# A change to a kernel

A Trainium2 kernel in Tile. Each change is traced through the code before it is run; then its result is given, and at the end why.

## The inputs

From the reference program:

~~~python
D_MODEL = 1024
BATCH = 1
SEQ = 256
DEPTH = 2
N_MIXERS = 2
N_POOL_LAYERS = (DEPTH + 1) // 2
N_DN_LAYERS = DEPTH // 2
RMS_EPS = 1e-6
POOL_WINDOWS = (2, 4, 8, 16)
POOL_GROUPS = len(POOL_WINDOWS)
POOL_GROUP_DIM = D_MODEL // POOL_GROUPS
DN_HEAD_DIM = 128
DN_HEADS = D_MODEL // DN_HEAD_DIM
DN_KEY_DIM = DN_HEADS * DN_HEAD_DIM
DN_CONV = 4
DN_CHUNK = 64
DN_IN_DIM = 4 * DN_KEY_DIM + 2 * DN_HEADS
DENSE_FF = 2816
N_EXPERTS = 8
TOP_K = 2
EXPERT_FF = 3584
DEPTH_2 = 1
MEM_LEN = 256
HD = 64
SB_HEADS = 8
FOX_HEADS = 8
MEM_HEADS = 4
MEM_HD = 128
D_SB = SB_HEADS * HD
D_FOX = FOX_HEADS * HD
D_MEM = MEM_HEADS * MEM_HD
N_BRANCH = 3
D_FF = 4 * D_MODEL
BLOCK_Q = 128
EPS = 1e-6
NEG_INF = -1e30
SPLITS = (D_SB, D_SB, D_SB, D_FOX, D_FOX, D_FOX, FOX_HEADS, D_MEM, N_BRANCH * D_MODEL)
D_IN = sum(SPLITS)
_drawn_inputs = setup_inputs
def setup_inputs(seed=0):
    out = dict(first_inputs(seed))
    for name, value in second_inputs(seed + 1).items():
        if name != "x":
            out[name + "_2"] = value
    return out
def setup_inputs(seed=0):
    import zlib
    import numpy as np
    out = dict(_drawn_inputs(seed))
    spreads = {}
    factors = {'g_mix_norm_2': 5.423,
     'g_mem_norm_2': 8.0,
     'g_fox_q_2': 8.0,
     'g_fox_k_2': 8.0,
     'g_mem_q_2': 8.0,
     'g_mem_k_2': 8.0,
     'g_mlp_norm_2': 9.36}
    for name, (base, spread) in spreads.items():
        noise = np.random.default_rng([zlib.crc32(name.encode()), seed]).standard_normal(out[name].shape)
        drawn = base * np.exp(spread * noise) if base else spread * noise
        out[name] = __import__('jax').numpy.asarray(drawn.astype(out[name].dtype))
    for name, factor in factors.items():
        out[name] = (out[name] * factor).astype(out[name].dtype)
    return out
~~~

## The kernel

This version passes the check below. Parts that the changes do not touch are left out, as marked.

~~~python
import math
from contextlib import ExitStack, contextmanager, nullcontext
import numpy as np
import concourse.bass as bass
import concourse.tile as tile
from concourse import mybir
from concourse._compat import with_exitstack
F32 = mybir.dt.float32
F32R = mybir.dt.float32r
BF16 = mybir.dt.bfloat16
I32 = mybir.dt.int32
AF = mybir.ActivationFunctionType
OP = mybir.AluOpType
AX = mybir.AxisListType
PSUM = bass.MemoryType.PSUM
D = 1024
NT = 256
KD = D // 128
FF0 = 2816
FF1 = 4096
NE = 8
FE = 3584
FFC = (1024, 1024, 1024, 512)
# ... lines 24 to 29 stand in the diff
NEG = -1.0e30
HD = 64
OFF_SBQ, OFF_SBK, OFF_SBV = 0, 512, 1024
OFF_FQ, OFF_FK, OFF_FV = 1536, 2048, 2560
OFF_FL, OFF_MQ, OFF_GT = 3072, 3080, 3592
def tblk(name, c0, k=KD, w=128):
    return (name, "t", c0, k, w)
def nrow(name, r0, c0, w, k=1):
    return (name, "n", r0, c0, w, k)
def ffn_units(pairs, up_units, down):
    out = []
    for i in range(pairs + 1):
        if i < pairs:
            out += up_units(i)
        if i:
            out += [nrow(down, 2 * (i - 1) + r, 0, D) for r in range(2)]
    return out
def plan_first():
    u = [nrow("pool_w_in", k, 0, D) for k in range(KD)]
    u += [("pool_w_group", "g", g) for g in range(4)]
# ... lines 50 to 57 stand in the diff
    for p in range(4):
        for part in range(2, 4):
            u += [tblk("dn_w_in", part * 1024 + (2 * p + r) * 128) for r in range(2)]
    u += [nrow("dn_w_out", k, 0, D) for k in range(KD)]
    return u
def plan_moe():
# ... lines 64 to 72 stand in the diff
    return u + last
def plan_second():
    w = "w_in_2"
    u = [tblk(w, OFF_FL, KD, 8)]
    def nat(c0):
        return [nrow(w, j, c0, 512, 2) for j in range(0, KD, 2)]
# ... lines 79 to 87 left out
    for c0 in (OFF_FQ, OFF_FK, OFF_FV, OFF_MQ):
        u += nat(c0)
# ... lines 90 to 92 left out
    u += [nrow("w_out_2", k, 0, D) for k in range(KD)]
# ... lines 94 to 100 left out
    if kind == "n":
        return u[4] * u[5]
    if kind == "g":
        return 512
    return u[5]
def pack_tiles(units, cap, first=()):
# ... lines 107 to 113 stand in the diff
        n += c
    tiles.append((cur, n))
    return tiles
def lay_unit(inp, u):
    w = inp[u[0]][0]
    kind = u[1]
    if kind == "t":
        _, _, c0, k, n = u
        return w[:k * 128, c0:c0 + n].reshape(k, 128, n).transpose(1, 0, 2).reshape(128, k * n)
    if kind == "n":
        _, _, r0, c0, n, k = u
        return w[r0 * 128:(r0 + k) * 128, c0:c0 + n].reshape(k, 128, n).transpose(1, 0, 2).reshape(128, k * n)
    if kind == "g":
        return w[u[2]].reshape(2, 128, 256).transpose(1, 0, 2).reshape(128, 512)
    _, _, e, r, c0, n = u
    return w[e, r * 128:(r + 1) * 128, c0:c0 + n]
def lay_stream(inp, units, cap, first=()):
    tiles = pack_tiles(units, cap, first)
    out = np.empty(128 * sum(n for _, n in tiles), np.float32)
    o = 0
    for us, n in tiles:
        blk = out[o:o + 128 * n].reshape(128, n)
        c = 0
        for u in us:
            m = unit_cols(u)
            blk[:, c:c + m] = lay_unit(inp, u)
# ... lines 140 to 142 left out
def const_cols():
    p = np.arange(128)[:, None]
    f = np.arange(128)[None, :]
    parts = {}
    parts["ident"] = (p == f)
    parts["tri"] = (p <= f)
    parts["tris"] = (p < f)
    parts["low"] = (p >= f)
    parts["ones"] = np.ones((128, 128))
    parts["ones2"] = (p // 64 == f // 64)
    parts["negi"] = np.where(p <= f, 0.0, NEG)
    parts["negs"] = np.where(p < f, 0.0, NEG)
    parts["negc"] = np.where(p >= f, 0.0, NEG)
    parts["iota"] = f + 0 * p
    for s in (1, 2, 4, 8, 16, 32, 64):
        parts["lv%d" % s] = ((p // s) == (f // s) + 1) & ((p // (2 * s)) == (f // (2 * s)))
    parts["m1t"] = ((f // 1) == (p // 1) + 1) & ((p // 2) == (f // 2))
    parts["lt8"] = np.broadcast_to((np.arange(8)[None, :] < np.arange(8)[:, None]).reshape(1, 64), (128, 64))
    icnt = np.zeros((128, 8))
    for g, w in enumerate((2, 4, 8, 16)):
        for t in range(2):
            icnt[:, t * 4 + g] = 1.0 / np.minimum(np.arange(t * 128, t * 128 + 128) + 1, w)
    parts["icnt"] = icnt
    return {k: np.ascontiguousarray(v, dtype=np.float32) for k, v in parts.items()}
def slot_const():
    f = np.broadcast_to(np.arange(128), (128, 128))
    quad = np.arange(128)[:, None] // 32 == np.arange(4)
    return np.concatenate([f % 64, 64 + f % 32, quad], axis=1).astype(np.float32)
def band_const():
    s = np.arange(128)[:, None]
    t = np.arange(256)[None, :]
    out = np.zeros((128, 4, 2, 256), np.float32)
    for g, w in enumerate((2, 4, 8, 16)):
        cnt = np.minimum(t + 1, w)
# ... lines 177 to 179 left out
    return out.reshape(128, 2048)
def small_cols(inp):
    parts = {}
    parts["conv"] = inp["dn_conv_w"][0].reshape(4, 24, 128).transpose(2, 1, 0).reshape(128, 96)
    parts["ng"] = inp["dn_norm_g"][0].reshape(128, 1)
    fq = inp["g_fox_q_2"][0]
    fk = inp["g_fox_k_2"][0]
    parts["fqg"] = np.concatenate([fq, fq]).reshape(128, 1)
# ... lines 188 to 199 stand in the diff
                     inp["final_norm_g"], inp["pool_scale"][0], inp["g_mem_norm_2"][0],
                     inp["g_mix_norm_2"][0], inp["g_mlp_norm_2"][0]])
# ... lines 202 to 208 stand in the diff
        "band": band_const(),
        "slots": slot_const(),
        "w_first": lay_stream(inp, plan_first(), RAW_D),
        "w_moe": lay_stream(inp, plan_moe(), RAW_M),
        "w_second": lay_stream(inp, plan_second(), RAW_D),
    }
CH = [(r, c) for r in range(2) for c in range(2)]
def cs(c):
    return slice(c * 128, (c + 1) * 128)
class Stream:
    def __init__(self, kb, units, src, cap, first=(), spare=()):
        self.kb, self.src, self.cap = kb, src, cap
        self.raw = None
        self.tiles = pack_tiles(units, cap, first)
        self.units = units
        self.where = []
        for i, (us, n) in enumerate(self.tiles):
            c = 0
            for u in us:
                self.where.append((i, c))
                c += unit_cols(u)
        self.offs = [0]
        for _, n in self.tiles:
            self.offs.append(self.offs[-1] + n)
        self.loaded = {}
        self.next_load = 0
        self.i = 0
        self.spare = spare
    def pool(self, i):
        return self.raw[i % len(self.raw)] if isinstance(self.raw, list) else self.raw
    def load(self, pieces=1):
        i = self.next_load
        if i >= len(self.tiles):
            return
        n = self.tiles[i][1]
        r = self.pool(i).tile([128, self.cap], F32, name="raw")
        step = n // pieces
        for c in range(0, n, step):
            ap = bass.AP(tensor=self.src.tensor, offset=self.src.offset + self.offs[i] * 128 + c,
                         ap=[[n, 128], [1, step]])
            self.kb.nc.sync.dma_start(r[:, c:c + step], ap)
        self.loaded[i] = r
        self.next_load += 1
    def plain(self, expect=None):
        u = self.units[self.i]
        assert expect is None or u[0] == expect, (u, expect)
        t, c = self.where[self.i]
        self.i += 1
        while self.next_load <= t:
            self.load()
        return self.loaded[t][:, c:c + unit_cols(u)]
    def nxt(self, expect=None):
        nc = self.kb.nc
        n = unit_cols(self.units[self.i])
        raw = self.plain(expect)
        hi = self.kb.wsp.tile([128, 1024], F32R, name="whi")
        lo = self.kb.wsp.tile([128, 1024], F32R, name="wlo")
        eng = nc.gpsimd if self.i in self.spare else nc.vector
        with self.kb.held():
            nc.scalar.copy(hi[:, :n], raw)
# ... lines 269 to 276 stand in the diff
        spots = self.tags.setdefault(tag or name, [])
        if len(spots) < bufs:
            spots.append(self.end)
            self.end += n
            assert self.end <= RAW_M
        else:
            spots.append(spots.pop(0))
        a = self.t[:, spots[-1]:spots[-1] + n]
        if dtype != F32:
            a = a.bitcast(dtype)
        if len(shape) == 3:
            a = a.rearrange("p (a b) -> p a b", a=shape[1])
        return a
class KB:
    def __init__(self, ctx, tc, I, out):
        self.ctx, self.tc, self.I, self.out = ctx, tc, I, out
# ... lines 293 to 298 stand in the diff
        nc, I = self.nc, self.I
        enter, pool = self.ctx.enter_context, self.pool
        self.cp = enter(pool("consts"))
        self.hp = enter(pool("hres"))
        self.gp = enter(pool("gp"))
        self.sp = enter(pool("small", 2))
        self.rxs = ExitStack()
        self.rx = self.rxs.enter_context(pool("rx", 4, side="right"))
        self.wsps = ExitStack()
        self.wsp = self.wsps.enter_context(pool("wsp", wsp, side="right"))
        self.h = self.hp.tile([128, 2, D], F32, name="h")
        x = I["x"].rearrange("(c p) d -> p c d", p=128)
        for c in range(2):
            nc.sync.dma_start(self.h[:, c], x[:, c])
        self.g0 = self.row(0)
# ... lines 314 to 316 left out
        nc.sync.dma_start(ct[:, :128], I["cst"][:, :128])
        self.C = {}
# ... lines 319 to 322 left out
        m = sum(w for _, w in SMALL_COLS)
        st = self.cp.tile([128, m], F32, name="smallc")
# ... lines 325 to 328 left out
        slots = self.cp.tile([128, 260], F32, name="slots")
        self.C["iotas"], self.C["quad"] = slots[:, :256], slots[:, 256:]
        self.st = Stream(self, plan_first(), I["w_first"], RAW_D)
        self.stm = Stream(self, plan_moe(), I["w_moe"], RAW_M)
        self.st2 = Stream(self, plan_second(), I["w_second"], RAW_D, spare=SPARE_2)
        def rest():
            nc.sync.dma_start(ct[:, 128:], I["cst"][:, 128:])
            nc.sync.dma_start(st, I["small"])
            nc.sync.dma_start(slots, I["slots"])
        self.rest = rest
    def start(self):
        self.st.load(self.st.tiles[0][1] // 1024)
        self.hsum(self.h, 0)
        self.hsum(self.h, 1)
    def row(self, i):
        g = self.gp.tile([128, D], F32, name="grow", bufs=2)
        r = self.I["rows"]
        self.nc.sync.dma_start(g, bass.AP(tensor=r.tensor, offset=r.offset + i * D, ap=[[0, 128], [1, D]]))
        return g
    def mm3(self, out, l, r, first, last):
        mm = self.nc.tensor.matmul
        mm(out, l[0], r[0], start=first, stop=False)
        mm(out, l[0], r[1], start=False, stop=False)
        mm(out, l[1], r[0], start=False, stop=last)
    def split_ps(self, hi, lo, ps):
        self.last_hi = self.nc.scalar.copy(hi, ps)
# ... lines 355 to 357 left out
    def first(self, ins, others):
# ... lines 359 to 363 left out
        return self.tc.high_priority(offset=n) if n else nullcontext()
# ... lines 365 to 373 left out
    def behind(self, last=None):
        hi, lo = last or (self.last_hi, self.last_lo)
        with self.tc.issue_after(hi.ins), self.tc.issue_after(lo.ins):
            yield
# ... lines 378 to 384 left out
        for _ in range(3):
# ... lines 386 to 396 left out
        for _ in range(3):
# ... lines 398 to 411 left out
        t = self.sp.tile([128, 1], F32, name="st")
        self.sts[c] = self.nc.vector.scalar_tensor_tensor(t, s[:, 0:1], EPS, s[:, 1:2], op0=OP.add, op1=OP.add)
        (self.r if r is None else r)[c] = self.rsqrt1(t, "r%d" % c)
    def norm_t(self, h, g, pool, ps, dst=None, name="xn", tname="xT", tag="pt", r=None, tpool=None, prio=1000,
               late=(), tight=False):
        nc = self.nc
        r = r or self.r
        los = []
        xn = dst or pool.tile([128, 2, D], F32, name=name)
        hi = (tpool or pool).tile([128, KD, NT], F32R, name=tname + "h")
        lo = (tpool or pool).tile([128, KD, NT], F32R, name=tname + "l")
        for c in range(2):
            with self.soon(prio):
                for q in range(2):
                    sl = slice(q * 512, (q + 1) * 512)
                    self.last_xn = nc.vector.scalar_tensor_tensor(xn[:, c, sl], h[:, c, sl], r[c], g[:, sl],
                                                                  op0=OP.mult, op1=OP.mult)
                    if late and c == 0 and q == 1:
                        self.first(self.last_xn, late)
                    p = ps.tile([128, 4, 128], F32, name=tag)
                    for j in range(4):
                        nc.tensor.transpose(p[:, j], xn[:, c, (4 * q + j) * 128:(4 * q + j + 1) * 128], self.C["ident"])
                    if tight and c == 1 and q == 1:
                        self.first(self.last_xn, los)
                    self.split_ps(hi[:, 4 * q:4 * q + 4, c * 128:(c + 1) * 128],
                                  lo[:, 4 * q:4 * q + 4, c * 128:(c + 1) * 128], p)
                    if c == 0:
                        los.append(self.last_lo)
        return xn, (hi, lo)
    def lin_t(self, st, xT, out, name, k=KD):
# ... lines 442 to 452 left out
    def small_n(self, st, xT, name, n, pool, ps, tag="pt"):
# ... lines 454 to 462 left out
        for c in range(2):
            nc.tensor.transpose(p[:, c], t[:, cs(c)], self.C["ident"][:n, :n])
        return p
    def lin_n(self, st, xT, acc, name, k=KD, group=4):
        for j in range(0, k, group):
            ws = [st.nxt(name) for _ in range(group)]
            xs = [(xT[0][:, j + i], xT[1][:, j + i]) for i in range(group)]
            self.rows_acc(ws, xs, acc, j == 0, j + group == k)
    def acc_tiles(self, ps):
        return [[ps.tile([128, 512], F32, name="acc%d%d" % (c, n)) for n in range(2)] for c in range(2)]
    def add_acc(self, acc):
        self.late = []
        for c in range(2):
            with self.soon(1000):
                for n in range(2):
                    s = self.h[:, c, n * 512:(n + 1) * 512]
                    ins = self.nc.vector.tensor_tensor(s, acc[c][n], s, op=OP.add)
# ... lines 480 to 482 left out
    def pool_layer(self, st):
        nc, tc, I = self.nc, self.tc, self.I
        with self.pool("pl", 1) as pl, self.pool("plps", 4, space=PSUM) as ps, \
                self.pool("placc", 1, space=PSUM) as pa:
            xn, xT = self.norm_t(self.h, self.g0, pl, ps)
            acc = self.acc_tiles(pa)
            self.lin_n(st, xT, acc, "pool_w_in")
            self.rest()
            band = pl.tile([128, 4, 2, NT], F32, name="band")
            nc.sync.dma_start(band, I["band"].rearrange("p (g s t) -> p g s t", g=4, s=2))
            bandr = pl.tile([128, 4, 2, NT], F32R, name="bandr")
            nc.scalar.copy(bandr, band)
            room = Slab(self.rx)
            uh = room.tile([128, 2, D], F32R, name="uh")
            ul = room.tile([128, 2, D], F32R, name="ul")
            for c in range(2):
                for n in range(2):
                    s = slice(n * 512, (n + 1) * 512)
                    self.split_ps(uh[:, c, s], ul[:, c, s], acc[c][n])
            mh = pl.tile([128, KD, NT], F32R, name="mh", tag="xTh")
            ml = pl.tile([128, KD, NT], F32R, name="ml", tag="xTl")
            for b in range(0, KD, 2):
                p = ps.tile([128, 2, NT], F32, name="pt")
                for r in range(2):
                    ch = slice((b + r) * 128, (b + r + 1) * 128)
                    gi = b // 2
                    for i, (u, s) in enumerate(((uh, 0), (ul, 0), (uh, 1), (ul, 1))):
                        nc.tensor.matmul(p[:, r], u[:, s, ch], bandr[:, gi, s], start=i == 0, stop=i == 3)
                self.split_ps(mh[:, b:b + 2], ml[:, b:b + 2], p)
            sc = self.row(5)
            icnt = self.C["icnt"]
            wg = [st.nxt("pool_w_group") for _ in range(4)]
            for c in range(2):
                for q in range(2):
                    p = ps.tile([128, 2, NT], F32, name="pt")
# ... lines 518 to 523 left out
                                     k == 0, k == 1)
                    y = pl.tile([128, 2, NT], F32, name="ysc", bufs=2)
                    for r in range(2):
                        gi = 2 * q + r
                        nc.vector.scalar_tensor_tensor(y[:, r], p[:, r], icnt[:, c * 4 + gi:c * 4 + gi + 1],
                                                       sc[:, gi * 256:(gi + 1) * 256], op0=OP.mult, op1=OP.mult)
# ... lines 530 to 536 stand in the diff
            sq = self.last_sq
            late = () if gate else self.late
            _, xT = self.norm_t(self.h, self.row(row), pl, ps, late=late, tight=not gate)
            self.hold(sq, self.last_xn, 2)
            acc = self.acc_tiles(pa)
            prev = None
            def block(name):
                p = ps.tile([128, 2, NT], F32, name="pt")
                for r in range(2):
                    self.lin_t(st, xT, p[:, r], name)
# ... lines 547 to 555 stand in the diff
                        pg = block(gate)
                        nc.scalar.activation(t, pg, AF.Silu)
                        pu = block(up)
                        nc.vector.tensor_tensor(t, pu, t, op=OP.mult)
                    else:
                        pu = block(up)
                        nc.scalar.activation(t, pu, AF.Relu)
# ... lines 563 to 566 left out
                    cur = (th, tl)
                if prev:
                    ws = [st.nxt(down) for _ in range(2)]
                    self.rows_acc(ws, [(prev[0][:, r], prev[1][:, r]) for r in range(2)], acc, i == 1, i == pairs)
                prev = cur
            if not last:
                self.add_acc(acc)
                return
            o = self.out.rearrange("(c p) d -> p c d", p=128)
            for c in range(2):
                for n in range(2):
                    sl = slice(n * 512, (n + 1) * 512)
                    nc.vector.tensor_tensor(self.h[:, c, sl], acc[c][n], self.h[:, c, sl], op=OP.add)
                    (nc.sync, nc.scalar)[n].dma_start(o[:, c, sl], self.h[:, c, sl])
    def deltanet(self, st):
        tc = self.tc
        with self.pool("dn", 1) as pl, self.pool("dnps", 2, space=PSUM) as pa, \
                self.pool("dnpm", 1, space=PSUM) as pm:
# ... lines 585 to 591 stand in the diff
        nc, C = self.nc, self.C
        mm = nc.tensor.matmul
        V = nc.vector
        p = self.small_n(st, xT, "dn_w_in", 16, pl, pm, tag="pm3")
        beta = pl.tile([128, 2, 8], F32, name="beta")
        a = pl.tile([128, 2, 8], F32, name="ain")
        V.tensor_tensor(a, p[:, :, 8:16], C["dtb"][:, None, :].to_broadcast([128, 2, 8]), op=OP.add)
# ... lines 599 to 606 left out
        nc.scalar.activation(al, C["alog"], AF.Exp)
        V.scalar_tensor_tensor(gd, gd, -1.0, al[:, None, :].to_broadcast([128, 2, 8]), op0=OP.mult, op1=OP.mult)
# ... lines 609 to 611 left out
        nc.scalar.copy(gc, p)
# ... lines 613 to 622 left out
    def dn_core(self, st, xT, dec, pl, wk, pa, pm):
        nc, C = self.nc, self.C
# ... lines 625 to 627 left out
        def proj(part, hp):
            ps = pa.tile([128, 2, NT], F32, name="pt")
# ... lines 630 to 643 left out
        def normed(part, hp, y):
            p = pm.tile([128, 4, 128], F32, name="pn", bufs=2)
            for i, (r, c) in enumerate(CH):
                nc.tensor.transpose(p[:, i], y[:, r, cs(c)], C["ident"])
# ... lines 648 to 655 left out
            V.tensor_tensor(n, p, rs[:, :, None].to_broadcast([128, 4, 128]), op=OP.mult)
            p = pm.tile([128, 2, NT], F32, name="pn", bufs=2)
            for i, (r, c) in enumerate(CH):
                nc.tensor.transpose(p[:, r, cs(c)], n[:, i], C["ident"])
# ... lines 660 to 668 left out
        for room in (qk2, kq, vs):
# ... lines 670 to 676 left out
            p = pm.tile([128, 4, 128], F32, name="pn", bufs=2)
# ... lines 678 to 700 left out
        for _ in range(3):
            self.stm.load()
        oT = (pl.tile([128, KD, NT], F32R, name="oTh", tag="xTh"), pl.tile([128, KD, NT], F32R, name="oTl", tag="xTl"))
        acc = [[pm.tile([128, 512], F32, name="pn", bufs=2) for n in range(2)],
# ... lines 705 to 707 left out
            p = pa.tile([128, 4, 128], F32, name="pt")
            for i in range(4):
                nc.tensor.transpose(p[:, i], o[:, i], C["ident"])
# ... lines 711 to 732 left out
    def dn_solve(self, hp, qT, kT, wk, pm, beta, dt):
        nc, C = self.nc, self.C
# ... lines 735 to 742 left out
        solve, _, kq, _ = self.rooms
# ... lines 744 to 752 left out
        T = solve.tile([128, 4, 64], F32, name="tinv", bufs=2)
        W = wk.tile([128, 4, 128], F32, name="winv", bufs=4)
        V.tensor_tensor(W, N, b4(C["m1t"]), op=OP.mult)
        V.tensor_tensor(W, b4(C["ident"]), W, op=OP.subtract)
# ... lines 757 to 763 left out
                nc.tensor.transpose(p[:, i], W[:, i], C["ident"])
# ... lines 765 to 779 left out
        nc, C = self.nc, self.C
# ... lines 781 to 786 left out
            nc.tensor.transpose(p[:, i], vT[:, r, cs(c)], C["ident"])
# ... lines 788 to 834 left out
    def route(self, pl, rp, ps):
        nc, tc, C, V = self.nc, self.tc, self.C, self.nc.vector
        st = self.st
# ... lines 838 to 843 left out
        hT = rp.tile([128, KD, NT], F32, name="hgT")
        hg = rp.tile([128, 2, D], F32, name="hg")
        self.hn = pl.tile([128, 2, D], F32, name="hn")
        lg = pl.tile([128, 2, NE], F32, name="lg")
        for c in range(2):
            for q in range(2):
                sl = slice(q * 512, (q + 1) * 512)
                ins = V.tensor_tensor(hg[:, c, sl], self.h[:, c, sl], g[:, sl], op=OP.mult)
                if c == 0 and q == 1:
                    self.first(ins, self.late + [self.sts[0]])
                p = ps.tile([128, 4, 128], F32, name="pt")
                for j in range(4):
                    nc.tensor.transpose(p[:, j], hg[:, c, (4 * q + j) * 128:(4 * q + j + 1) * 128], C["ident"])
                copied = nc.scalar.copy(hT[:, 4 * q:4 * q + 4, cs(c)], p)
            if c == 0:
                self.first(copied, [self.sqs[1, 0], self.sqs[1, 1]])
# ... lines 860 to 863 left out
            p = ps.tile([128, NE], F32, name="pt")
            for k in range(KD):
                mm(p, hT[:, k, cs(c)], C["rw"][:, k * NE:(k + 1) * NE], start=k == 0, stop=k == KD - 1)
            V.scalar_tensor_tensor(lg[:, c], p, self.r[c], C["rb"], op0=OP.mult, op1=OP.add)
            V.tensor_scalar(self.hn[:, c], hg[:, c], self.r[c], None, op0=OP.mult)
        self.hs = [rp.tile([128, 2, D], F32R, name=n, tag=t) for n, t in (("hnh", "hgT"), ("hnl", "hg"))]
        for c in range(2):
            nc.scalar.copy(self.hs[0][:, c], self.hn[:, c])
            V.tensor_tensor(self.hs[1][:, c], self.hn[:, c], self.hs[0][:, c].bitcast(F32), op=OP.subtract)
        rank = rp.tile([128, 2, NE], F32, name="rank")
        gt = rp.tile([128, 2, NE, NE], F32, name="gt")
        eq = rp.tile([128, 2, NE, NE], F32, name="eq")
        lb = lg[:, :, None, :].to_broadcast([128, 2, NE, NE])
        l1 = lg[:, :, :, None].to_broadcast([128, 2, NE, NE])
        V.tensor_tensor(gt, lb, l1, op=OP.is_gt)
        V.tensor_tensor(eq, lb, l1, op=OP.is_equal)
        V.tensor_tensor(eq, eq, C["lt8"].rearrange("p (a b) -> p a b", a=NE)[:, None].to_broadcast([128, 2, NE, NE]),
# ... lines 881 to 884 left out
        far = rp.tile([128, 2, NE], F32, name="far")
        selb = rp.tile([128, 2, NE], BF16, name="selb")
        V.tensor_scalar(selb, rank, 2.0, None, op0=OP.is_lt)
        V.tensor_scalar(far, rank, 2.0, 1024.0, op0=OP.is_ge, op1=OP.mult)
        p = ps.tile([128, 3, NE], F32, name="pt")
# ... lines 890 to 898 left out
        m = rp.tile([128, 2], F32, name="mx")
        V.tensor_reduce(m, lg, axis=AX.X, op=OP.max)
        V.tensor_tensor(lg, lg, m[:, :, None].to_broadcast([128, 2, NE]), op=OP.subtract)
        nc.scalar.activation(lg, lg, AF.Exp)
        self.gates = pl.tile([128, 2, NE], F32, name="gates")
        self.weigh = lg, pl.tile([128, 2], F32, name="sg")
    def gate(self):
        V = self.nc.vector
        lg, m = self.weigh
        V.tensor_tensor(lg, lg, self.sel, op=OP.mult)
# ... lines 909 to 932 stand in the diff
        self.xg = pl.tile([128, KD, NE, 96], F32, name="xg")
        for b in range(2):
            es = slice(4 * b, 4 * b + 4)
            oh = rp.tile([128, 2, 4, 96], F32R, name="oh")
            for c in range(2):
                ins = V.tensor_tensor(oh[:, c], C["iota"][:, None, :96].to_broadcast([128, 4, 96]),
                                      self.pos[:, c, es][:, :, None].to_broadcast([128, 4, 96]), op=OP.is_equal)
            if b == 0:
                with self.tc.issue_after(ins.ins):
                    self.gate()
            for k in range(KD):
                p = ps.tile([128, 4, 96], F32, name="pt")
                for c in range(2):
                    for x in self.hs:
                        mm(p, x[:, c, k * 128:(k + 1) * 128], oh[:, c],
                           start=c == 0 and x is self.hs[0], stop=c == 1 and x is self.hs[1])
                if k % 2:
                    V.tensor_copy(self.xg[:, k, es], p)
                else:
                    nc.scalar.copy(self.xg[:, k, es], p)
# ... lines 953 to 959 left out
    def spread(self, e, wk, pt):
        nc, C, V = self.nc, self.C, self.nc.vector
        og = wk.tile([128, 2, 256], F32, name="og", bufs=1)
# ... lines 963 to 965 left out
        p = pt.tile([128, 2, 2, 128], F32, name="pt")
        for r in range(2):
            for t in range(2):
                nc.tensor.transpose(p[:, r, t], og[:, t, r * 128:(r + 1) * 128], C["ident"])
        first = wk.tile([128, 2, 128], F32, name="og1")
        nc.scalar.copy(first, p[:, 0])
        more = wk.tile([128, 4, 2, 128], F32, name="og2", bufs=1)
        for n in range(4):
            nc.scalar.activation(more[:, n], p[:, 1], AF.Copy, scale=C["quad"][:, n:n + 1])
        return first, more
    def experts(self, raws):
        with self.pool("mogu", 1, space=PSUM) as pg, self.pool("most", 3, space=PSUM) as pt, \
                self.pool("mody", 1, space=PSUM) as pd:
            with self.pool("mow", 2) as wk, self.tc.manual_schedule(engines={mybir.EngineType.PE}):
                self.expert_loop(wk, pg, pt, pd)
            raws.close()
            self.rxs.close()
    def expert_loop(self, wk, pg, pt, pd):
        nc, C, V = self.nc, self.C, self.nc.vector
        mm = nc.tensor.matmul
        st = self.stm
        self.pins[2] = 0
        spreads = {}
        gx = pg.tile([128, 2, 256], F32, name="gx")
# ... lines 990 to 993 left out
        chunks = [(e, c) for e in range(NE) for c in range(len(FFC))]
        acc = {}
# ... lines 996 to 1002 left out
        def extra(r, xg, ws, w, ks=range(KD)):
            for k in ks:
                for q in range(4):
                    mm(gx[q * 32:(q + 1) * 32, r, :w], xg[:, k, 64:96], ws[k][:, q * w:(q + 1) * w],
                       start=k == 0, stop=k == KD - 1, skip_group_check=True)
        def both(r, p, xg, ws, w):
# ... lines 1009 to 1011 left out
            n = RAW_M // w
            for k in range(0, KD, n):
                ks = range(k, min(KD, k + n))
                main(p, xg, ws, w // 2, ks)
                with self.tc.If(count[e] > 64):
                    extra(r, xg, ws, w // 4, ks)
        def extra_down(hTx, ws, c):
            n = len(ws) // 4
            for f, w in enumerate(ws):
                g, j = divmod(f, n)
                for q in range(4):
                    mm(dx[q * 32:(q + 1) * 32], hTx[:, j, g * 32:(g + 1) * 32], w[:, q * 256:(q + 1) * 256],
                       start=c == 0 and f == 0, stop=c == len(FFC) - 1 and f == len(ws) - 1, skip_group_check=True)
        for e in range(NE):
            count[e] = nc.values_load(self.counts[0:1, e:e + 1], engines=(mybir.EngineType.PE,), min_val=0, max_val=NT)
        def scatter(e):
            first, more = spreads.pop(e)
            y, yx = ys.pop(e)
            for t in range(2):
                ps = [pt.tile([128, 512], F32, name="pt") for _ in range(2)]
                for n in range(2):
                    mm(ps[n], first[n * 64:(n + 1) * 64, t], y[n * 64:(n + 1) * 64], start=True, stop=True)
                with self.tc.If(count[e] > 64):
                    for n in range(4):
                        mm(ps[n // 2][:, (n % 2) * 256:(n % 2 + 1) * 256], more[:, n, t], yx,
                           start=False, stop=True, skip_group_check=True)
                for n in range(2):
                    hs = self.h[:, t, n * 512:(n + 1) * 512]
                    self.late = [V.tensor_tensor(hs, ps[n], hs, op=OP.add)]
        ys = {}
        for i in range(len(chunks) + 1):
            cur = None
            if i < len(chunks):
# ... lines 1045 to 1050 stand in the diff
                hid = wk.tile([128, 512], F32, name="hid")
                nc.scalar.activation(hid[:, :w // 2], p[:, :w // 2], AF.Silu)
                if ys:
                    scatter(e0)
                if c == 2:
                    spreads[e] = self.spread(e, wk, pt)
                wu = [st.plain("moe_w_up") for _ in range(KD)]
                p = pg.tile([128, 512], F32, name="pu")
                both(1, p, xg, wu, w)
                V.tensor_tensor(hid[:, :w // 2], p[:, :w // 2], hid[:, :w // 2], op=OP.mult)
                if e:
# ... lines 1062 to 1072 stand in the diff
                    acc[e0] = pd.tile([128, 512], F32, name="dacc")
                wd = [st.plain("moe_w_down") for _ in range(FFC[c0] // 128)]
                for f, wf in enumerate(wd):
                    s, j = divmod(f, len(wd) // 2)
# ... lines 1077 to 1082 stand in the diff
                    nc.tensor.transpose(p[:, j], hid[:, j * 128:(j + 1) * 128], C["ident"])
                cur_hT = wk.tile([128, 4, 128], F32, name="hT")
                nc.scalar.copy(cur_hT[:, :w // 256], p[:, :w // 256])
                with self.tc.If(count[e] > 64):
                    for j in range(w // 512):
                        nc.tensor.transpose(tx[:, j], hidx[:, j * 128:(j + 1) * 128], C["ident"])
                    if c:
                        extra_down(hTx, wd, c0)
                cur_hTx = wk.tile([128, 2, 128], F32, name="hTx")
                V.tensor_copy(cur_hTx[:, :w // 512], tx[:, :w // 512])
                cur = (e, c, cur_hT, cur_hTx)
            if prev and c0 == len(FFC) - 1:
                with self.tc.If(count[e0] > 64):
                    extra_down(hTx, wd, c0)
                y = wk.tile([128, 512], F32, name="y", bufs=1)
                nc.scalar.copy(y, acc.pop(e0))
# ... lines 1099 to 1101 left out
            prev = cur
        scatter(NE - 1)
    def block2(self, st):
        nc, V = self.nc, self.nc.vector
        with self.pool("b2", 1) as pl, ExitStack() as first:
            px = first.enter_context(self.pool("b2x", 1))
            with self.pool("b2ps", 3, space=PSUM) as pa, self.pool("b2pm", 1, space=PSUM) as pm:
                xT, finish = self.entry(px, pl, pa)
                lf, nF = self.forget(st, xT, pl, pm)
                q, k, v = self.qkv(pl)
                for b in range(4):
                    p = self.pair_t(st, xT, "w_in_2", pa)
                    nc.scalar.activation(q[:, b], p[:, 0], AF.Copy, scale=0.125)
                    nc.scalar.copy(k[:, b], p[:, 1])
                    if b == 1:
                        finish()
                self.nat(st, xT, pa, v)
                first.close()
                with self.pool("b2w", 2) as wk:
                    self.mix(st, xT, (q, k, v), lf, nF, pl, wk, pa, pm)
# ... lines 1122 to 1124 left out
    def nat(self, st, xT, pa, t):
        acc = [pa.tile([128, 512], F32, name="pt") for _ in range(2)]
        for c, p in enumerate(self.nat512(st, xT, "w_in_2", acc)):
            self.nc.scalar.copy(t[:, c], p)
        return [t[:, c] for c in range(2)]
    def entry(self, px, pl, ps):
        nc, V = self.nc, self.nc.vector
        hg = px.tile([128, 2, D], F32, name="hg")
        r2 = {}
        ss = [[self.sp.tile([128, 2], F32, name=n) for n in ("ss", "ss2")] for _ in range(2)]
# ... lines 1135 to 1143 left out
        self.first(scale(V, 0, 1), self.late)
# ... lines 1145 to 1147 left out
        t1, t2 = [[self.sp.tile([128, 1], F32, name=n) for _ in range(2)] for n in ("st", "st2")]
# ... lines 1149 to 1154 left out
        _, xT = self.norm_t(hg, self.gm, px, ps, r=r2, tpool=pl, prio=0, tight=True)
        self.hold(sq, self.last_xn, 5)
        last = self.last_hi, self.last_lo
# ... lines 1158 to 1164 left out
    def pair_t(self, st, xT, name, pa, k=KD):
        p = pa.tile([128, 2, NT], F32, name="pt")
# ... lines 1167 to 1169 left out
    def nat512(self, st, xT, name, acc):
        for k in range(0, KD, 2):
            w = st.nxt(name)
            for c in range(2):
                cs = slice(c * 128, (c + 1) * 128)
                for r in range(2):
                    self.mm3(acc[c], (xT[0][:, k + r, cs], xT[1][:, k + r, cs]),
                             (w[0][:, r * 512:(r + 1) * 512], w[1][:, r * 512:(r + 1) * 512]),
                             k + r == 0, k + r == KD - 1)
        return acc
    def heads(self, ps2, n, gain, out, wk, ps, tag="pt", bufs=None):
        nc, V = self.nc, self.nc.vector
        w = 512 // n
        for c in range(2):
            sq = wk.tile([128, 512], F32, name="hsq", tag="e2")
            nc.scalar.activation(sq, ps2[c], AF.Square)
            s = wk.tile([128, n], F32, name="hs%d" % n)
            V.tensor_reduce(s, sq.rearrange("p (h d) -> p h d", h=n), axis=AX.X, op=OP.add)
            V.tensor_scalar(s, s, 1.0 / w, EPS, op0=OP.mult, op1=OP.add)
            r = self.rsqrt(s, wk, n, "hr%d" % n)
            V.tensor_tensor(sq.rearrange("p (h d) -> p h d", h=n), ps2[c].rearrange("p (h d) -> p h d", h=n),
                            r[:, :, None].to_broadcast([128, n, w]), op=OP.mult)
            p = ps.tile([128, 4, 128], F32, name=tag, bufs=bufs)
            for j in range(4):
                nc.tensor.transpose(p[:, j], sq[:, j * 128:(j + 1) * 128], self.C["ident"])
            nc.scalar.activation(out[:, :, cs(c)], p, AF.Copy, scale=gain)
    def forget(self, st, xT, pl, pm):
        nc, C, V = self.nc, self.C, self.nc.vector
# ... lines 1198 to 1200 left out
        V.tensor_tensor(fl, p, C["bf"][:, None, :].to_broadcast([128, 2, 8]), op=OP.add)
# ... lines 1202 to 1211 left out
    def mix(self, st, xT, first, lf, nF, pl, wk, pa, pm):
        nc, C, V = self.nc, self.C, self.nc.vector
        mk, mv = self.mk, self.mv
# ... lines 1215 to 1218 left out
        raw = pl.tile([128, 2, 2, 512], F32, name="fqk", tag="merged")
# ... lines 1220 to 1222 left out
                t = wk.tile([128, 2, NT], F32, name="gate")
# ... lines 1224 to 1245 left out
        self.heads(nat(pl.tile([128, 2, 512], F32, name="mqn", tag="v2", bufs=2)), 4, C["mqg"], mq, wk, pm, tag="pr", bufs=2)
# ... lines 1247 to 1253 left out
        acc = [[pm.tile([128, 512], F32, name="pz", bufs=2) for n in range(2)],
# ... lines 1255 to 1265 left out
        nc, C, V = self.nc, self.C, self.nc.vector
# ... lines 1267 to 1295 left out
    def fox(self, hb, q, k, v, lf, nF, o, wk, pm):
        nc, C, V = self.nc, self.C, self.nc.vector
        mm = nc.tensor.matmul
        po = pm.tile([128, NT], F32, name="po")
        for r in range(2):
# ... lines 1301 to 1328 left out
                nc.tensor.transpose(pT[:, j * 128:(j + 1) * 128], z[:, j * 128:(j + 1) * 128], C["ident"])
            pt = wk.tile([128, 384], F32, name="fxp", tag="s2")
# ... lines 1331 to 1334 left out
    def mematt(self, hh, mq, mk, mv, o, wk, pm):
        nc, C, V = self.nc, self.C, self.nc.vector
# ... lines 1337 to 1354 left out
                nc.tensor.transpose(pT[:, s, c * 128:(c + 1) * 128], z[:, c, s * 128:(s + 1) * 128], C["ident"])
        pt = wk.tile([128, 2, NT], F32, name="mmp", tag="s2")
# ... lines 1357 to 1361 left out
    def rare(self, pg, pt, pd):
        st = self.stm
# ... lines 1364 to 1367 left out
        with self.tc.If(most > 96, preferred_fallthrough_block=False):
            room = [st.pool(st.next_load + i).tile([128, RAW_M], F32, name="raw") for i in range(2)]
# ... lines 1370 to 1372 left out
    def overflow(self, first, room, pg, pt, pd):
        nc, C, V = self.nc, self.C, self.nc.vector
# ... lines 1375 to 1390 left out
        V.tensor_scalar(pos, self.pos[:, 0:2], -float(first), None, op0=OP.add)
        for e in range(NE):
# ... lines 1393 to 1395 left out
            for q in range(2):
                p = pt.tile([128, 512], F32, name="pt")
# ... lines 1398 to 1401 left out
                nc.scalar.copy(xg[:, q * 512:(q + 1) * 512], p)
            p = pt.tile([128, 260], F32, name="pt")
            for c in range(2):
                nc.tensor.transpose(p[:, c * 128:(c + 1) * 128], oh[:, c], C["ident"])
            for c in range(2):
                mm(p[:, 256:257], oh[:, c], self.gates[:, c, e:e + 1], start=c == 0, stop=c == 1)
            nc.scalar.copy(oht, p[:, :257])
            acc = [pd.tile([128, 512], F32, name="dacc"), self.dx]
            f0 = 0
            for fw in FFC:
                halves = range(fw // 512)
                for part, name in enumerate(("moe_w_gate", "moe_w_up")):
                    p = [pg.tile([128, 512], F32, name=n) for n in ("pg", "pu")]
# ... lines 1415 to 1425 left out
                for s in halves:
                    p = pt.tile([128, 512], F32, name="pt")
                    for j in range(4):
                        nc.tensor.transpose(p[:, j * 128:(j + 1) * 128], hid[:, (4 * s + j) * 128:(4 * s + j + 1) * 128],
                                            C["ident"])
                    nc.scalar.copy(hT[:, s * 512:(s + 1) * 512], p)
                for k in range(fw // 128):
                    w = unit(("moe_w_down", "e", e, f0 // 128 + k, 0, D))
                    for s in range(2):
                        mm(acc[s], hT[:, k * 128:(k + 1) * 128], w[:, s * 512:(s + 1) * 512],
                           start=f0 == 0 and k == 0, stop=f0 + fw == FE and k == fw // 128 - 1)
                f0 += fw
            for s in range(2):
                ys = y[:, s * 512:(s + 1) * 512]
                nc.scalar.activation(ys, acc[s], AF.Copy, scale=oht[:, 256:257])
                for t in range(2):
                    p = pt.tile([128, 512], F32, name="pt")
# ... lines 1443 to 1446 left out
def build(ctx, tc, I, out):
    kb = KB(ctx, tc, I, out)
    kb.setup(5)
    raws = ExitStack()
    kb.st.raw = raws.enter_context(kb.pool("rawa", 3, side="right"))
# ... lines 1452 to 1469 stand in the diff
                    kb.route(pl, rp, ps)
                    kb.gf, kb.gm = kb.row(4), kb.row(7)
                    kb.gather(pl, rp, ps)
            kb.experts(raws)
        kb.wsp = kb.ctx.enter_context(kb.pool("wspb", 5, side="right"))
        kb.st2.raw = raws.enter_context(kb.pool("rawb", 3, side="right"))
        kb.block2(kb.st2)
    kb.ffn(kb.st2, 8, 16, "w_ff_up_2", "w_ff_down_2", last=True)
    raws.close()
_OUT = (1, NT, D)
def kernel(**inputs):
# ... lines 1481 to 1487 left out
    out = nc.dram_tensor("out_0_dram", (NT, D), F32, kind="ExternalOutput").ap()
# ... lines 1489 to 1491 left out
    return r.results[0]["out_0_dram"].reshape(_OUT)
~~~

## The check

Each version is built for the chip and then run in the instruction-level simulator with its race detector on. The run must end, and the outputs must be finite and agree with the reference within bounds. A version can fail by a data race, a semaphore race, a deadlock, NaN or inf, wrong values, a read of memory that it has not written, or a refusal by the build. The simulator fills memory that was never written with NaN and refuses most reads of bytes that still belong to an earlier tile. Tile gives a tile its slot at its first write; tiles of one tag take their slots in the order in which the code first writes them, while other ready work may be reordered; a deadlock over slots is found when the kernel is built.

## Change 1, to the kernel above

~~~diff
--- before.py
+++ after.py
@@ -24,6 +24,7 @@
 RAW_D = 3072
 RAW_M = 4096
 RAWS_M = 8
+MEM_AT = (1, 1)
 SPARE_2 = list(range(2, 6)) + list(range(85, 91))
 LN_EXP = "natural_log_exp_and_others"
 EPS = 1e-6
@@ -50,8 +51,6 @@
     u += ffn_units(11, lambda i: [tblk("ffn_w_gate", (2 * i + r) * 128) for r in range(2)]
                    + [tblk("ffn_w_up", (2 * i + r) * 128) for r in range(2)], "ffn_w_down")
     u += [tblk("dn_w_in", 4096, KD, 16)]
-    for c0 in (0, 512):
-        u += [nrow("w_mem_kv_2", k, c0, 512, 2) for k in range(0, KD, 2)]
     for p in range(4):
         for part in range(2):
             u += [tblk("dn_w_in", part * 1024 + (2 * p + r) * 128) for r in range(2)]
@@ -64,9 +63,13 @@
     u, last = [], []
     for e in range(NE):
         f0 = 0
-        for w in FFC:
+        for c, w in enumerate(FFC):
+            if (e, c) == MEM_AT:
+                u += [nrow("mem_2", 0, 0, D, 2)]
             for name in ("moe_w_gate", "moe_w_up"):
                 u += [(name, "e", e, k, f0, w) for k in range(KD)]
+            if (e, c) == MEM_AT:
+                u += [nrow("w_mem_kv_2", k, c0, 512, 2) for c0 in (512, 0) for k in range(0, KD, 2)]
             u += last
             last = [("moe_w_down", "e", e, (f0 + f) // 128, 0, D) for f in range(0, w, 128)]
             f0 += w
@@ -107,7 +110,7 @@
     tiles, cur, n = [], [], 0
     for u in units:
         c = unit_cols(u)
-        if n + c > (first[len(tiles)] if len(tiles) < len(first) else cap):
+        if n + c > (first[len(tiles)] if len(tiles) < len(first) else cap) or cur and cur[-1][0] == "mem_2":
             tiles.append((cur, n))
             cur, n = [], 0
         cur.append(u)
@@ -188,12 +191,13 @@
     parts["fkg"] = np.concatenate([fk, fk]).reshape(128, 1)
     parts["mqg"] = inp["g_mem_q_2"][0].reshape(128, 1)
     parts["mkg"] = inp["g_mem_k_2"][0].reshape(128, 1)
+    parts["mng"] = inp["g_mem_norm_2"][0].reshape(KD, 128).T
     parts["rw"] = inp["moe_router_w"][0].reshape(KD, 128, NE).transpose(1, 0, 2).reshape(128, KD * NE)
     for n, a in (("dtb", "dn_dt_bias"), ("alog", "dn_a_log"), ("rb", "moe_router_b"), ("bf", "b_forget_2")):
         parts[n] = np.broadcast_to(inp[a][0].reshape(1, 8), (128, 8))
     return parts
 SMALL_COLS = [("conv", 96), ("ng", 1), ("fqg", 1), ("fkg", 1), ("mqg", 1), ("mkg", 1),
-              ("dtb", 8), ("alog", 8), ("rb", 8), ("bf", 8), ("rw", 64)]
+              ("dtb", 8), ("alog", 8), ("rb", 8), ("bf", 8), ("mng", KD), ("rw", 64)]
 def lay_inputs(inputs):
     inp = {k: np.asarray(v) for k, v in inputs.items()}
     rows = np.stack([inp["norm_mix_g"][0], inp["norm_ffn_g"][0], inp["norm_mix_g"][1], inp["norm_ffn_g"][1],
@@ -202,7 +206,6 @@
     sm = small_cols(inp)
     return {
         "x": np.ascontiguousarray(inp["x"][0]),
-        "mem": np.ascontiguousarray(inp["mem_2"][0]),
         "rows": np.ascontiguousarray(rows),
         "small": np.ascontiguousarray(np.concatenate([sm[n] for n, _ in SMALL_COLS], axis=1)),
         "cst": np.concatenate([v for v in const_cols().values()], axis=1),
@@ -269,8 +272,8 @@
             eng.tensor_tensor(lo[:, :n], raw, hi[:, :n].bitcast(F32), op=OP.subtract)
         return hi, lo
 class Slab:
-    def __init__(self, pool):
-        self.t = pool.tile([128, RAW_M], F32, name="raw")
+    def __init__(self, pool=None, t=None):
+        self.t = pool.tile([128, RAW_M], F32, name="raw") if t is None else t
         self.end, self.tags = 0, {}
     def tile(self, shape, dtype, name, tag=None, bufs=1):
         n = int(np.prod(shape[1:]))
@@ -293,6 +296,7 @@
         self.nc = tc.nc
         self.r, self.sts, self.sqs = {}, {}, {}
         self.pins = [None, None, 0]
+        self.keys = None
     def pool(self, name, bufs=1, **kw):
         return self.tc.tile_pool(name=name, bufs=bufs, reuse_waits="tile", **kw)
     def setup(self, wsp):
@@ -530,7 +534,7 @@
                     hs = self.h[:, c, q * 512:(q + 1) * 512]
                     nc.vector.tensor_tensor(hs, y.rearrange("p a b -> p (a b)"), hs, op=OP.add)
                 self.hsum(self.h, c)
-    def ffn(self, st, row, pairs, up, down, gate=None, last=False, at=-1, extra=None):
+    def ffn(self, st, row, pairs, up, down, gate=None, last=False):
         nc, tc = self.nc, self.tc
         with self.pool("ff", 1) as pl, self.pool("ffps", 4, space=PSUM) as ps, \
                 self.pool("ffacc", 1, space=PSUM) as pa:
@@ -547,9 +551,6 @@
                 return p
             for i in range(pairs + 1):
                 cur = None
-                if i == at:
-                    with self.behind():
-                        extra(ps)
                 if i < pairs:
                     t = pl.tile([128, 2, NT], F32, name="hid", bufs=2)
                     if gate:
@@ -585,7 +586,6 @@
             with self.pool("dnx", 1) as px:
                 _, xT = self.norm_t(self.h, self.row(2), px, pa, tpool=pl)
                 dec = self.dn_decay(st, xT, pl, pm)
-                self.memory(st, pa, pm)
             with self.pool("dnw", 2) as wk:
                 self.dn_core(st, xT, dec, pl, wk, pa, pm)
     def dn_decay(self, st, xT, pl, pm):
@@ -909,24 +909,37 @@
         V.tensor_reduce(m, lg, axis=AX.X, op=OP.add)
         V.reciprocal(m, m)
         V.tensor_tensor(self.gates, lg, m[:, :, None].to_broadcast([128, 2, NE]), op=OP.mult)
-    def mem_norm(self, ps):
-        nc = self.nc
-        rp = Slab(self.rx)
-        mem = rp.tile([128, 2, D], F32, name="mem")
-        m = self.I["mem"].rearrange("(c p) d -> p c d", p=128)
+    def mem_norm(self, st):
+        m = st.plain("mem_2")
+        self.mem = Slab(t=st.loaded[st.where[st.i - 1][0]])
+        mem = self.mem.tile([128, 2, D], F32, name="mem")
         r = {}
         for c in range(2):
-            nc.sync.dma_start(mem[:, c], m[:, c])
             self.hsum(mem, c, r=r)
-        _, self.mT = self.norm_t(mem, self.row(6), rp, ps, dst=mem, tname="mT", r=r, tpool=Slab(self.rx))
-        self.rp = rp
-    def memory(self, st, pa, pm):
+            self.nc.vector.tensor_scalar(mem[:, c], mem[:, c], r[c], None, op0=OP.mult)
+        return mem
+    def memory(self, st, mem, pt, pg):
         nc, C = self.nc, self.C
-        acc = [pm.tile([128, 512], F32, name="pn", bufs=2) for _ in range(2)]
-        self.heads(self.nat512(st, self.mT, "w_mem_kv_2", acc), 4, C["mkg"], self.mk, self.rp, pa)
-        acc = [pm.tile([128, 512], F32, name="pm%d" % i) for i in range(2)]
-        for c, p in enumerate(self.nat512(st, self.mT, "w_mem_kv_2", acc)):
-            nc.scalar.copy(self.mv[:, c], p)
+        mT = self.mem.tile([128, KD, NT], F32, name="mT")
+        for c in range(2):
+            for q in range(2):
+                p = pt.tile([128, 4, 128], F32, name="pt")
+                for j in range(4):
+                    nc.tensor.transpose(p[:, j], mem[:, c, (4 * q + j) * 128:(4 * q + j + 1) * 128], C["ident"])
+                nc.vector.tensor_tensor(mT[:, 4 * q:4 * q + 4, cs(c)], p,
+                                        C["mng"][:, 4 * q:4 * q + 4, None].to_broadcast([128, 4, 128]), op=OP.mult)
+        for acc in ([pt.tile([128, 512], F32, name="pt") for _ in range(2)],
+                    [pg.tile([128, 512], F32, name=n) for n in ("pg", "pu")]):
+            for k in range(0, KD, 2):
+                w = st.plain("w_mem_kv_2")
+                for r in range(2):
+                    for c in range(2):
+                        nc.tensor.matmul(acc[c], mT[:, k + r, cs(c)], w[:, r * 512:(r + 1) * 512],
+                                         start=k + r == 0, stop=k + r == KD - 1)
+            if self.keys is None:
+                for c in range(2):
+                    nc.scalar.copy(self.mv[:, c], acc[c])
+            self.keys = acc
     def gather(self, pl, rp, ps):
         nc, C, V = self.nc, self.C, self.nc.vector
         mm = nc.tensor.matmul
@@ -1045,6 +1058,8 @@
                 e, c = chunks[i]
                 w = FFC[c]
                 xg = self.xg[:, :, e]
+                if (e, c) == MEM_AT:
+                    mem = self.mem_norm(st)
                 wg = [st.plain("moe_w_gate") for _ in range(KD)]
                 p = pg.tile([128, 512], F32, name="pg")
                 both(0, p, xg, wg, w)
@@ -1062,11 +1077,13 @@
                     with self.tc.If(count[e] > 64):
                         extra(0, xg, wg, w // 4)
                         extra(1, xg, wu, w // 4)
-                if (e, c) == (1, 1):
+                if (e, c) == (1, 2):
                     self.rare(pg, pt, pd)
                 hidx = wk.tile([128, 256], F32, name="hidx")
                 nc.scalar.activation(hidx[:, :w // 4], gx[:, 0, :w // 4], AF.Silu)
                 V.tensor_tensor(hidx[:, :w // 4], gx[:, 1, :w // 4], hidx[:, :w // 4], op=OP.mult)
+                if (e, c) == MEM_AT:
+                    self.memory(st, mem, pt, pg)
             if prev:
                 e0, c0, hT, hTx = prev
                 if c0 == 0:
@@ -1077,6 +1094,8 @@
                     for n in range(2):
                         mm(acc[e0][n * 64:(n + 1) * 64], hT[:, j, s * 64:(s + 1) * 64], wf[:, n * 512:(n + 1) * 512],
                            start=c0 == 0 and f == 0, stop=c0 == len(FFC) - 1 and f == len(wd) - 1)
+            if i < len(chunks) and (e, c) == MEM_AT:
+                self.heads(self.keys, 4, C["mkg"], self.mk, Slab(t=self.mem.t), pt)
             if i < len(chunks):
                 p = pt.tile([128, 4, 128], F32, name="pt")
                 for j in range(w // 256):
@@ -1452,18 +1471,17 @@
     kb.stm.raw = kb.rx
     kb.start()
     kb.pool_layer(kb.st)
+    kb.ffn(kb.st, 1, 11, "ffn_w_up", "ffn_w_down", gate="ffn_w_gate")
+    kb.deltanet(kb.st)
+    raws.close()
+    kb.wsps.close()
+    more = raws.enter_context(kb.pool("rawm", 4, side="right"))
+    kb.stm.raw = [kb.rx] * 4 + [more] * 4
+    for _ in range(4):
+        kb.stm.load()
     with kb.pool("mkv") as mkp:
         kb.mk = mkp.tile([128, 4, NT], F32, name="mk")
         kb.mv = mkp.tile([128, 2, 512], F32, name="mv")
-        kb.ffn(kb.st, 1, 11, "ffn_w_up", "ffn_w_down", gate="ffn_w_gate", at=6,
-               extra=kb.mem_norm)
-        kb.deltanet(kb.st)
-        raws.close()
-        kb.wsps.close()
-        more = raws.enter_context(kb.pool("rawm", 4, side="right"))
-        kb.stm.raw = [kb.rx] * 4 + [more] * 4
-        for _ in range(4):
-            kb.stm.load()
         with kb.pool("moe") as pl:
             with kb.pool("rt") as rp:
                 with kb.pool("rtps", 4, space=PSUM) as ps:
~~~

### Trace

1. Hunks in order.
- `MEM_AT = (1, 1)` is new. `plan_first` loses the 8 `w_mem_kv_2` units. `plan_moe` gains `mem_2` (2048 columns) and 8 kv units at chunk (1,1). `pack_tiles` closes a tile after `mem_2`.
- `small_cols` gains `mng` (8 columns), and the input `mem` goes. `Slab` accepts an existing tile. `self.keys = None` is added.
- `ffn` loses `at` and `extra`. `deltanet` loses its `memory` call.
- `mem_norm` and `memory` now work in a stream tile, with PSUM tags `pt`, `pg` and `pu`.
- `expert_loop` calls `mem_norm`, `memory` and `heads` at (1,1). `rare` moves from (1,1) to (1,2).
- `build` allocates `mk` and `mv` after deltanet.

2. Does the stream order match consumption? At (1,1) the plan gives mem, 8 gate, 8 up, 8 kv, then `last`, the 8 down units of (1,0). The loop calls `mem_norm`, `wg`, `wu`, `memory` and then `wd`. The two agree. The kv units come as c0 = 512 and then 0. `memory` copies the first result to `mv` while `self.keys is None` and keeps the second as keys. The old order was keys, then values, and the new plan reverses both sides.

3. Where does `mem_2` sit in its tile? `mem_norm` carves from column 0, so the unit must start there. In units of 1024 columns, expert 0 takes 16 + 24 + 24 + (8 + 8) = 80, and (1,0) takes 16 + 4. The sum is 104, which is 26 full tiles of 4096. Then 4096 + 2048 > 4096 opens tile 26 with mem at column 0. The next gate unit meets `cur[-1][0] == "mem_2"` and flushes. For an empty `cur` the added condition is false. The data layout is `w[0:256].reshape(2,128,1024).transpose(1,0,2)`, which equals the old `(c p) d -> p c d`.

4. Slab room: mem is 2 * 1024 = 2048 columns and mT is 8 * 256 = 2048, so the end is 4096 and `assert self.end <= RAW_M` holds. The second half of tile 26 is not loaded by DMA. `tensor_tensor(mT[...], p, ...)` writes all of it for each c and q before a matmul reads it. VectorE takes one PSUM tensor here (`p`) and one SBUF tensor (`mng`), which is legal.

5. `mng` is `reshape(KD, 128).T`, so entry [p, k] is the gain of feature k*128+p. Feature k*128+p lies on partition p of block k in mT, and `SMALL_COLS` lists it with width KD. The row scale `r[c]` is applied before the transpose, one value per token partition. That closes the normalisation.

6. PSUM for `memory` at (1,1): values use two of the three `pt` slots, and keys use `pg` and `pu`. The earlier `pg` and `pu` tiles were last read by the `Silu` and the multiply into `hid`, both earlier in the code. `heads` needs one `pt` at a time while the keys stay in `pg` and `pu`. The next `pg` tile comes in chunk (1,2), after `heads`. No cycle arises there.

7. Raw slots: could tile 34 need the slot of tile 26? Counting from the mem tile: gate is 27-28, up 29-30, kv 31-32, down 33-34. The `rx` pool serves indices 0 to 3 mod 8, so 26, 27, 32, 33 and 34 are all its tiles, over 4 slots. When tile 34 is first written, 26 is still wanted by `Slab(t=self.mem.t)` after the down matmuls. Tile 27 (half of `wg`) has its last reads in `extra(0, xg, wg, ...)`, earlier in PE order. A free-slot allocator gives 34 the slot of 27. Only strict rotation would close a cycle, so this stays a possibility and nothing certain.

8. Now the moved `rare`. `overflow` takes `acc = [pd.tile([128, 512], F32, name="dacc"), self.dx]`. The pool is `self.pool("mody", 1, space=PSUM)`, so tag `dacc` has one slot. Which `dacc` is live at each position?
- Iteration (1,0): prev is (0,3). Its downs end, and `nc.scalar.copy(y, acc.pop(e0))` frees expert 0's tile.
- Iteration (1,1), old place: `rare` stands before `if prev:`. Expert 1's `dacc` is not yet allocated, so the slot is free. `self.dx` is also idle, because `extra_down` for (1,0) comes later in that iteration.
- Iteration (1,1), after that point: c0 == 0 runs `acc[e0] = pd.tile([128, 512], F32, name="dacc")`, and the matmuls with `start=c0 == 0 and f == 0` write it.
- Iteration (1,2), new place: `rare` runs with `acc[1]` holding the partial sum of (1,0). Chunks 1 and 2 are added in iterations (1,2) and (1,3). Chunk 3 and the copy to `y` come in iteration (2,0).

9. Can the second `dacc` wait its turn? Its first write is `mm(acc[s], ..., start=f0 == 0 and k == 0, ...)` inside the `If(most > 96)` block. It needs the only slot, whose release depends on every accessor of `acc[1]`, including the matmuls of (1,2) onward and the copy at (2,0). Those matmuls are on PE after `rare`, and `manual_schedule(engines={mybir.EngineType.PE})` holds PE to the written order. The block therefore waits for later PE work, and that work waits for the block. The branch being rare at run time does not matter, because its instructions are scheduled whenever the kernel is built. The lines of `rare` that call `overflow` are left out, but the definition and its arguments are printed, and nothing printed frees `dacc`.

10. `self.dx` has a related fault. At (1,1) `extra_down(hTx, wd, c0)` starts its sum with c == 0, and `overflow` at (1,2) would restart it. That would give wrong values on data that takes both branches, but it comes only after a build that succeeds.

11. Remaining places: `mk` and `mv` are allocated before the experts and written at (1,1), and `block2` reads them later inside the same `with`. The rooms of `rare` with next_load = 39 fall in `more` and `rx`. Tile 26 is released after `heads`.

12. Weighing: the stream layout, normalisation and PSUM use of `memory` hold. The riskier raw-slot question of step 7 depends on the allocator. The `dacc` cycle of steps 8 and 9 does not depend on schedule or data, and it is met when the build assigns slots. The forecast is a deadlock over the single `dacc` slot.

Verdict before the run: it deadlocks (chance of passing: 6 in 100).

### Result

The version deadlocked.

~~~text
DeadlockException: Deadlock detected!
Tile grow_19913 (needed by I-19914, InstDMACopy from kernel.py::350) is waiting for a slot of tag 'grow' (without tag= or offset=, a tile's tag is its name) of pool 'gp' (bufs=2); all of that tag's slots are held by grow_4926, grow_4928.
Tile og_13783 (needed by I-13784, InstTensorScalarPtr from kernel.py::977) is waiting for a slot of tag 'og' (without tag= or offset=, a tile's tag is its name) of pool 'mow' (bufs=1); all of that tag's slots are held by og_13065.
Tile dacc_6487 (needed by I-6455, BassTileConditionalBlock from kernel.py::1387) is waiting for a slot of tag 'dacc' (without tag= or offset=, a tile's tag is its name) of pool 'mody' (bufs=1); all of that tag's slots are held by dacc_6199.
Tile raw_12799 (needed by I-12800, InstDMACopy from kernel.py::252) is waiting for a slot of tag 'raw' (without tag= or offset=, a tile's tag is its name) of pool 'rx' (bufs=4); all of that tag's slots are held by raw_6433, raw_6435, raw_6437, raw_6439.
If the tiles on a line above must be live at the same time, raise bufs= for their tag or give some of them another tag.
  line 1507, in kernel: with tile.TileContext(nc) as tc:
~~~

## Trying a fix

Steps 8 and 9 found it: dacc_6199 is acc[1] of expert 1, dacc_6487 is the tile `overflow` wants inside block I-6455. `rare` needs a point with dacc and self.dx both idle. Iteration (2,1) supplies that and comes after tile 26 is released.

~~~diff
--- before.py
+++ after.py
@@ -1078,5 +1078,5 @@
                         extra(0, xg, wg, w // 4)
                         extra(1, xg, wu, w // 4)
-                if (e, c) == (1, 2):
+                if (e, c) == (2, 1):
                     self.rare(pg, pt, pd)
                 hidx = wk.tile([128, 256], F32, name="hidx")
~~~

At (2,1) expert 1's sum has been copied to y and scattered, and expert 2's dacc is allocated only after `rare`, so the one slot is free; self.dx is idle too, which also mends step 10. The stream stays aligned to whole tiles there, with gate and up consumed, as at the old place. Risks are left-out lines tied to expert 1, raw slots for the two rooms, or a fault in the memory work that the deadlock hid. These seem smaller than the gain. Chance of passing: 84 in 100.

The patched version passed the check.

The run confirms that the `dacc` cycle is gone and that the check finds no second fault behind it. The patched version was not run on a chip, and nothing printed shows whether the check's data takes the branch `If(most > 96)`. The patch cures the fault and keeps the change's memory work; it gives up only the place (1,2) for `rare`. The "tile 26" named before the patch, a number taken from the trace, is tile 25. That `self.dx` is idle rests partly on left-out lines.

## Why change 1 failed

A block that asks for a tile of a tag whose slots are all held must not stand, in a fixed engine order, before work that the release of every one of those slots needs. Here the tag has one slot. The message gives the held slot and `manual_schedule` gives the order. Before the change, `if (e, c) == (1, 1):` put `rare` after expert 0's tile was copied out and ahead of `if prev:`, where expert 1's is allocated.

On a chip. The build stops while the instructions are being ordered, so no program exists and nothing reaches a chip.

The trace in hindsight. The forecast was right; steps 8 and 9 decided it. Step 3 is false: "The sum is 104, which is 26 full tiles" should be 80 + 16 + 4 = 100, or 25 tiles, so mem is tile 25, still at column 0. Step 7 inherits it: "gate is 27-28, up 29-30, kv 31-32, down 33-34" should be 26-27, 28-29, 30-31 and 32-33, and its `rx` tiles are 25, 26, 27, 32 and 33. "Tile 26" in steps 4 and 11 is tile 25 as well. Step 11's "next_load = 39" becomes 38 if loading is on demand, so both rooms fall in `more`, not "`more` and `rx`"; the left-out lines of the loop or of `rare` could change that. Step 7's slot doubt is settled by the patched version, which leaves the memory work in place and builds. Step 10's restart of `self.dx` was not run by itself; in the patched version `rare` comes after the last `extra_down` of expert 1 and before the first of expert 2.

To carry over. When a block that allocates a tile from a one-slot tag is moved within an engine order that is kept by hand, list which tile of that tag is live at the new place and whether its last reader stands behind the block, even if the block's branch is rare.
